# A change to a kernel

A Trainium2 kernel in Tile. Each change is traced through the code before it is run; then its result is given, and at the end why.

## The inputs

From the reference program:

~~~python
D_MODEL = 2048
BATCH = 1
SEQ = 512
DEPTH = 1
DEC_BATCH = 8
DEC_SEQ = 4
PAST_LEN = 2048
PAGE_SIZE = 128
N_META = 16
WINDOW = 128
BLOCK = 128
A_HEADS = 16
A_KV_HEADS = 4
A_GROUP = A_HEADS // A_KV_HEADS
A_HEAD_DIM = 64
A_ROT_DIM = A_HEAD_DIM // 4
A_ROPE_THETA = 500000.0
A_WIDTH = A_HEADS * A_HEAD_DIM
A_KV_WIDTH = A_KV_HEADS * A_HEAD_DIM
R_HEADS = 8
R_KEY_DIM = 128
R_VAL_DIM = 256
R_QK_WIDTH = R_HEADS * R_KEY_DIM
R_V_WIDTH = R_HEADS * R_VAL_DIM
R_ROPE_THETA = 10000.0
R_CHUNK = 128
EPS = 1e-6
GN_EPS = 1e-5
NEG_INF = -1e30
SPLITS = (A_WIDTH, A_KV_WIDTH, A_KV_WIDTH, A_WIDTH, R_QK_WIDTH, R_QK_WIDTH, R_V_WIDTH, R_V_WIDTH, D_MODEL, D_MODEL)
SPLIT_POINTS = tuple(int(s) for s in np.cumsum(SPLITS)[:-1])
IN_WIDTH = sum(SPLITS)
kernel_name = "hybrid_swa_sink_retention_meta_step"
_first_inputs = setup_inputs
_narrow_inputs = setup_inputs
~~~

The reference program's inputs, by name, type and shape:

~~~text
x_prompt: float32 [1, 512, 2048]
x_sample: float32 [8, 4, 2048]
cache_win_k: float32 [1, 8, 128, 4, 64]
cache_win_v: float32 [1, 8, 128, 4, 64]
state_ret: float32 [1, 8, 8, 128, 256]
meta_tokens: float32 [16, 2048]
norm_gain: float32 [1, 2048]
w_in: float32 [1, 2048, 12800]
q_norm_gain: float32 [1, 64]
k_norm_gain: float32 [1, 64]
attn_sinks: float32 [1, 16]
ret_gn_gain: float32 [1, 2048]
ret_gn_bias: float32 [1, 2048]
w_branch_attn: float32 [1, 1024, 2048]
w_branch_ret: float32 [1, 2048, 2048]
w_out: float32 [1, 2048, 2048]
~~~

## The kernel

This version passes the check below. Parts that the changes do not touch are left out, as marked.

~~~python
from contextlib import ExitStack
import numpy as np
import concourse.bass as bass
import concourse.tile as tile
from concourse import mybir
from concourse._compat import with_exitstack
F32 = mybir.dt.float32
F32R = mybir.dt.float32r
AF = mybir.ActivationFunctionType
ALU = mybir.AluOpType
AX = mybir.AxisListType
P = 128
D = 2048
NK = 16
SEQ = 512
NS = 32
NM = 16
TF = 560
TC = 544
NEG = -1e30
RH = 8
LG = np.log(1.0 - np.exp(np.linspace(np.log(1.0 / 32), np.log(1.0 / 512), RH))).astype(np.float32)
C_QA, C_KA, C_VA, C_ZA = 0, 1024, 1280, 1536
C_QR, C_KR, C_VR, C_ZR, C_GA, C_GR = 2560, 3584, 4608, 6656, 8704, 10752
def rope_angles(pos, rot, theta):
    half = rot // 2
    arg = np.float32(-np.log(theta) * 2.0) * np.arange(half, dtype=np.float32) / np.float32(rot)
    inv = np.exp(arg.astype(np.float64))
    ang = pos.astype(np.float32)[:, None] * inv.astype(np.float32)[None, :]
    a = ang.astype(np.float64)
    return np.cos(a).astype(np.float32), np.sin(a).astype(np.float32)
def shape_tables():
    f = np.float32
    t = {}
    t["c_ident"] = np.eye(P, dtype=f)
    pos = np.concatenate([16 + np.arange(SEQ), 2048 + np.tile(np.arange(4), 8), np.arange(NM)])
# ... lines 37 to 51 left out
    for b in range(8):
        for g in range(4):
            for r in range(32):
                row = 32 * g + r
                tt = r % 4
                if r >= 16:
                    sm[b, row] = 0
                    continue
                sm[b, row, :128] = np.where(np.arange(128) > tt, 0, NEG)
                sm[b, row, 128 + 4 * b:128 + 4 * b + tt + 1] = 0
# ... lines 62 to 76 left out
    for b in range(8):
        for t1 in range(4):
            for t2 in range(t1 + 1):
                col = 32 * (b % 4) + 4 * (b // 4) + t1
                for r in range(3):
                    sd[:, 32 * r + 4 * b + t2, col] = np.exp((t1 - t2) * lg) * ks
    t["c_sdec"] = sd.astype(f)
    wk = np.zeros((P, 2, RH), np.float64)
    wk[:, 0] = np.exp((127.0 - np.arange(P))[:, None] * lg[None]) * ks
    wk[:96, 1] = np.exp((3.0 - np.arange(96) % 4)[:, None] * lg[None]) * ks
    wk[96:112, 1] = np.exp((15.0 - np.arange(16))[:, None] * lg[None]) * ks
    mb = ((np.arange(P)[:, None] % 32) // 4 == np.arange(8)[None, :]) & (np.arange(P) < 96)[:, None]
    t["c_small"] = np.concatenate([wk.reshape(P, 16), mb], 1).astype(f)
    return t
TABLES = shape_tables()
@with_exitstack
def hybrid_step(ctx: ExitStack, tc: tile.TileContext, A, O):
    nc = tc.nc
    NSLOT = 45
    W_AHEAD = 3
    NACT = 3
    LAG = 2
    D2, D3, D4, DQ = 3, 5, 4, 7
    ctx.enter_context(tc.manual_schedule())
    const = ctx.enter_context(tc.tile_pool(name="const", bufs=1))
    slotp = ctx.enter_context(tc.tile_pool(name="slotp", bufs=NSLOT))
    spl = ctx.enter_context(tc.tile_pool(name="spl", bufs=4))
    k4 = ctx.enter_context(tc.tile_pool(name="k4", bufs=6))
    sm = ctx.enter_context(tc.tile_pool(name="sm", bufs=3))
    dram = ctx.enter_context(tc.tile_pool(name="dram", bufs=1, space=bass.MemoryType.DRAM))
    st_setup, st_att, st_ret = ExitStack(), ExitStack(), ExitStack()
    pmain = ctx.enter_context(tc.tile_pool(name="pmain", bufs=2, space=bass.MemoryType.PSUM))
    psetup = st_setup.enter_context(tc.tile_pool(name="psetup", bufs=4, space=bass.MemoryType.PSUM))
    att = st_att.enter_context(tc.tile_pool(name="att", bufs=1))
    pools = {}
    def slot(dt=F32, name="slot"):
        return slotp.tile([P, TF], dt, tag="slot", name=name)
    def t4(dt=F32, name="t4"):
        return k4.tile([P, 1024], dt, tag="k4", name=name)
    def psb(name="psb"):
        return pools["side"].tile([P, 512], F32, tag="ps", name=name)
    def psmain(name="pm"):
        return pmain.tile([P, 2, 512], F32, tag="pm", name=name)
    def cst(shape, name, src=None, dt=F32):
        t = const.tile(shape, dt, name=name)
        if src is not None:
            nc.sync.dma_start(t, src)
        return t
    def tr(out, in_, n=P):
        nc.tensor.transpose(out, in_, ident[:n, :n])
    def split(hi, lo, src, eng=nc.vector):
        nc.scalar.activation(out=hi, in_=src, func=AF.Copy)
        eng.tensor_tensor(out=lo, in0=src, in1=hi.bitcast(F32), op=ALU.subtract)
    def r3(ap, n):
        return ap.rearrange("p (a n) -> p a n", n=n)
    a_scr = dram.tile([8, P, TC], F32, name="a_scr")
    m_scr = dram.tile([NK, P, TC], F32, name="m_scr")
    g_scr = dram.tile([NK, P, TC], F32, name="g_scr")
    r_scr = dram.tile([NK, P, TC], F32, name="r_scr")
    s_scr = dram.tile([NK, P, TC], F32, name="s_scr")
# ... lines 137 to 142 left out
    def load_x(i, cs=range(4)):
        for c in cs:
            t = slot(name="xin")
            nc.sync.dma_start(t[:, :512], xp[i][:, c * 512:c * 512 + 512])
            xparts[i].append(t[:, :512])
    ident = const.tile([P, P], F32, name="ident")
    gains_r = const.tile([48, P], F32, name="gains_r")
    def load_ext():
        xparts[4] = []
        for c in range(2):
            t = t4(name="xext")
            cs = slice(c * 1024, c * 1024 + 1024)
            nc.sync.dma_start(t[0:NS], A["x_sample"].rearrange("b t d -> (b t) d")[:, cs])
            nc.sync.dma_start(t[NS:48], A["meta_tokens"][:, cs])
            xparts[4] += [t[:48, :512], t[:48, 512:1024]]
    def rsqrt(out, in_, scale, eps, n):
        p = in_.shape[0]
        nc.vector.tensor_scalar(out=out, in0=in_, scalar1=scale, scalar2=eps, op0=ALU.mult, op1=ALU.add)
        nc.gpsimd.tensor_tensor(out=out, in0=out, in1=nhalf[:p, :n], op=ALU.pow)
    gains = cst([P, 48], "gains")
# ... lines 163 to 166 left out
    def sq(i, c):
        n = P if i < 4 else 48
        junk = att.tile([P, 512], F32, name="xjunk", bufs=2)
        x = xparts[i][c]
        if c % 2 == 0:
            nc.scalar.activation(out=junk[:n, :512], in_=x, func=AF.Square, accum_out=ss[:n, i, c:c + 1])
        else:
            nc.vector.scalar_tensor_tensor(out=junk[:n, :512], in0=x, scalar=1.0, in1=x, op0=ALU.mult,
                                           op1=ALU.mult, accum_out=ss[:n, i, c:c + 1])
    def rstd_side():
        dg = slot(name="diag")
        nc.vector.tensor_tensor(out=r3(dg[:, :512], P), in0=ident.unsqueeze(1).to_broadcast([P, 4, P]),
                                in1=xrs[:, 0:4].unsqueeze(2).to_broadcast([P, 4, P]), op=ALU.mult)
        nc.vector.tensor_scalar(out=dg[:48, 512:], in0=ident[:48, :48], scalar1=xrs[:48, 4:5], scalar2=None, op0=ALU.mult)
        yield 4
        pr = psb("prow"), psb("prowx")
        nc.tensor.matmul(pr[0], ones, dg[:, :512])
        nc.tensor.matmul(pr[1][:, :48], ones[:48], dg[:48, 512:])
        nc.scalar.activation(out=rrow[:, :512], in_=pr[0], func=AF.Copy)
        nc.scalar.activation(out=rrow[:, 512:], in_=pr[1][:, :48], func=AF.Copy)
    XH, XL = [], []
    def make_x(k, half):
# ... lines 189 to 191 left out
        px = psetup.tile([P, 512], F32, tag="px", name="px")
        c0, c1 = (0, 256) if half == 0 else (256, TF)
# ... lines 194 to 202 left out
    def start(j0, j1):
        load_x(0)
        nc.sync.dma_start(ident, A["c_ident"])
        for i, nm in enumerate(("norm_gain", "ret_gn_gain", "ret_gn_bias")):
            nc.sync.dma_start(gains_r[16 * i:16 * i + 16], A[nm].rearrange("o (k p) -> (o k) p", p=P))
        load_x(1, range(0, 2))
        run_load(j0, 0)
        load_x(1, range(2, 4))
        run_load(j0, 1)
        load_x(2)
        load_ext()
        load_x(3)
        run_load(j1, 0)
        run_load(j1, 1)
        for t, src in late_loads:
            nc.sync.dma_start(t, src)
        for c in range(4):
            sq(0, c)
        pg = psetup.tile([P, 512], F32, tag="px", name="pg")
        tr(pg[:, :48], gains_r, 48)
        nc.vector.tensor_copy(gains, pg[:, :48])
        for k in range(3):
            make_x(k, 0)
        run_split(j0, 0)
        plan = ({1: "10 11", 4: "12 13", 12: "20", 13: "21", 14: "22", 15: "23"},
                {1: "40 41", 3: "42 43", 6: "30", 8: "31", 10: "32", 12: "33"})
        j0.cuts = ((0, 256), (256, TF))
        for k in range(NK):
            if k + 3 < NK:
                make_x(k + 3, 0)
            for o in plan[0].get(k, "").split():
                sq(int(o[0]), int(o[1]))
            if k >= LAG:
                run_mm(j0, k - LAG, (0,))
            if k in (1, 5, 8):
                run_split(j0, {1: 1, 5: 2, 8: 3}[k])
        for k in range(3):
            make_x(k, 1)
            if k < LAG:
                run_mm(j0, k + NK - LAG, (0,))
        for k in range(NK):
            run_mm(j0, k, (1,))
            if k + 3 < NK:
                make_x(k + 3, 1)
            for o in plan[1].get(k, "").split():
                sq(int(o[0]), int(o[1]))
            if k % 4 == 3:
                run_split(j1, k // 4, nc.gpsimd)
        nc.vector.tensor_reduce(out=xrs, in_=ss, axis=AX.X, op=ALU.add)
        rsqrt(xrs, xrs, 1.0 / D, 1e-6, 5)
        st_setup.close()
        pools["side"] = ctx.enter_context(tc.tile_pool(name="pside", bufs=4, space=bass.MemoryType.PSUM))
        side_add(rstd_side(), 12)
        j0.evac(None)
    late_loads = []
    def lcst(shape, name, src, pool=const):
        t = pool.tile(shape, F32, name=name)
        late_loads.append((t, src))
        return t
    mask = lcst([P, 288], "mask", A["c_mask"], pool=att)
    arope = lcst([P, 2, 5, 1, 16], "arope", A["c_arope"].rearrange("p (s a o d) -> p s a o d", s=2, a=5, o=1), pool=att)
    small = lcst([P, 24], "small", A["c_small"])
    qkg = att.tile([P, 2, 1, 64], F32, name="qkg")
    late_loads.append((qkg[:, 0], A["q_norm_gain"].unsqueeze(0).to_broadcast([P, 1, 64])))
    late_loads.append((qkg[:, 1], A["k_norm_gain"].unsqueeze(0).to_broadcast([P, 1, 64])))
    sinkb = lcst([P, 16], "sinkb", A["attn_sinks"].to_broadcast([P, 16]))
    sinkr = att.tile([P, 1], F32, name="sinkr")
    sel = lcst([16, P], "sel", A["c_sel"], pool=att)
    sinkc = lcst([16, 1], "sinkc", A["attn_sinks"].rearrange("o h -> h o"), pool=att)
    class Job:
        def __init__(self, w, c0, nk, rhs, n, evac, pre=None, need=None, kdone=None):
            self.w, self.c0, self.nk, self.rhs, self.n, self.evac = w, c0, nk, rhs, n, evac
            self.pre, self.need, self.kdone, self.cuts = pre, need, kdone, None
            self.ps = None
            self.nsteps = nk // 4
    def run_load(job, hf):
        if hf == 0:
            job.raw, job.wsp = {}, {}
            if job.pre:
                job.pre()
        raw = t4(name="wraw")
        nk, n = (2, 512) if job in outs else (8, P)
        wv = job.w[hf * nk * P:(hf + 1) * nk * P, job.c0:job.c0 + n].rearrange("(k p) c -> p k c", p=P)
        nc.sync.dma_start(r3(raw, n), wv)
        job.raw[hf] = raw
    def run_split(job, s, eng=nc.vector):
        if job in outs:
            src = r3(job.raw[s // 2], 512)[:, s % 2]
            if s % 2:
                hi, lo = (late(F32R, "wspl")[:, :512] for _ in range(2))
            else:
                wt = spl.tile([P, 2, 512], F32R, tag="spl", name="wspl")
                hi, lo = wt[:, 0], wt[:, 1]
        else:
            src = r3(job.raw[s // 2], P)[:, 4 * (s % 2):4 * (s % 2) + 4]
            wt = spl.tile([P, 2, 4, P], F32R, tag="spl", name="wspl")
            hi, lo = wt[:, 0], wt[:, 1]
        split(hi, lo, src, eng)
        job.wsp[s] = hi, lo
        if s % 2 == 1 and job not in outs:
            job.raw.pop(s // 2)
    def run_mm(job, k, hs=(0, 1)):
        if k == 0 and not job.ps:
            job.ps = psmain("pproj")
        ps = job.ps
        cuts = job.cuts or ((0, job.n), (job.n, 2 * job.n))
        wh, wl = (w[:, k % 4] for w in job.wsp[k // 4])
        xh, xl = job.rhs(k)
        st, en = k == 0, k == job.nk - 1
        for w, x, a, e in ((wh, xh, st, False), (wh, xl, False, False), (wl, xh, False, en)):
            for h in hs:
                c0, c1 = cuts[h]
                nc.tensor.matmul(ps[:, h, :c1 - c0], w, x[:, c0:c1], start=a, stop=e)
    outs = []
    waiting, active = [], []
    clock = [0]
    def side_add(gen, delay=2):
        waiting.append([gen, clock[0] + delay])
    def side_step(nact=NACT, force=False):
        while waiting and len(active) < nact:
            active.append(waiting.pop(0))
        best = None
        for e in list(active):
            if e[1] <= clock[0] or force:
                if best is None or e[1] < best[1]:
                    best = e
                if not force:
                    break
        if best is None:
            return bool(active)
        try:
            d = next(best[0])
            best[1] = clock[0] + (d or 2)
        except StopIteration:
            active.remove(best)
        return True
    def side_drain(cond=lambda: False):
        while not cond() and (active or waiting):
            side_step(force=True)
    def run_jobs(jobs):
        steps = [(j, s) for j in jobs + outs for s in range(j.nsteps)]
        halves = [(j, h) for j in jobs + outs for h in range(j.nsteps // 2)]
        start(jobs[0], jobs[1])
        loaded, done_ = 4, 8
        for i, (j, s) in enumerate(steps):
            if i < 4:
                continue
            ahead = min(i + W_AHEAD, len(steps) - 1)
            while done_ <= ahead:
                while loaded < min(done_ // 2 + 3, len(halves)):
                    run_load(*halves[loaded])
                    loaded += 1
                run_split(*steps[done_])
                done_ += 1
            if j in outs:
                out_step(j, s)
                continue
            if s == 0 and j.need:
                side_drain(j.need)
            for k in range(4 * s, 4 * s + 4):
                run_mm(j, k)
                if j.kdone:
                    j.kdone(k)
                if k == j.nk - 1:
                    j.evac(r3ps(j))
                clock[0] += 1
                side_step()
    def r3ps(job):
        return job.ps[:, :, :job.n]
    def xr(k):
        return XH[k], XL[k]
    def evac_copy(ps, dst, n):
        nc.scalar.activation(out=r3(dst[:, :2 * n], n), in_=ps, func=AF.Copy)
    def evac_norm(ps, dst, n):
        nc.vector.tensor_tensor(out=r3(dst[:, :2 * n], n), in0=ps, in1=r3(rrow[:, :2 * n], n), op=ALU.mult)
    KH, KL = [None] * 4, [None] * 4
    done = {}
    rt = {}
    kxT = att.tile([P, 2, 48], F32, name="kxT")
    V4 = att.tile([P, 1024], F32, name="v4a")
    V4v = r3(V4, 256)
    vx = att.tile([48, 256], F32, name="vx")
    vz = att.tile([P, 4, 2, 64], F32, name="vz")
    nc.gpsimd.memset(vz, 0.0)
    vms = att.tile([P, 4, P], F32R, name="vms")
    qz = att.tile([P, 1024], F32, name="qz")
    qzv = qz.rearrange("p (b g c) -> p b g c", b=8, g=4)
    nc.gpsimd.memset(qz, 0.0)
    szs = att.tile([P, 8, 32], F32, name="szs")
    def to_tokens(raw, next_):
        kt = att.tile([P, 5, P], F32, tag="kt", name="kt", bufs=2)
        pa, pb = psb("pta"), psb("ptb")
        for i in range(4):
            tr(pa[:, i * P:i * P + P], raw[:, i * P:i * P + P])
        w = next_
        tr(pb[:w, :P], raw[:, SEQ:SEQ + w])
        nc.gpsimd.memset(kt[:, 4], 1.0)
        nc.vector.tensor_tensor(out=kt[:, 0:4], in0=r3(pa, P), in1=xrs[:, 0:4].unsqueeze(2).to_broadcast([P, 4, P]),
                                op=ALU.mult)
        nc.vector.tensor_scalar(out=kt[:w, 4], in0=pb[:w, :P], scalar1=xrs[:w, 4:5], scalar2=None, op0=ALU.mult)
        return kt
    def norm_rope(kt, which):
        kv = kt.rearrange("p a (h d) -> p (a h) d", d=64)
        k4d = kt.rearrange("p a (h d) -> p a h d", d=64)
        sq = att.tile([P, 10, 64], F32, tag="sq", name="sq", bufs=1)
        nc.scalar.activation(out=sq, in_=kv, func=AF.Square)
        rs = sm.tile([P, 10, 1], F32, name="rs")
        rs2 = rs.rearrange("p a o -> p (a o)")
        nc.vector.tensor_reduce(out=rs2, in_=sq, axis=AX.X, op=ALU.add)
        rsqrt(rs2, rs2, 1.0 / 64, 1e-6, 10)
        yield 6
        nc.vector.tensor_tensor(out=kv, in0=kv, in1=rs.to_broadcast([P, 10, 64]), op=ALU.mult)
        nc.vector.tensor_tensor(out=kv, in0=kv, in1=qkg[:, which].to_broadcast([P, 10, 64]), op=ALU.mult)
        t1 = att.tile([P, 5, 2, 16], F32, name="rt1")
        t2 = att.tile([P, 5, 2, 16], F32, name="rt2")
        cc = arope[:, 0].to_broadcast([P, 5, 2, 16])
        nc.vector.tensor_tensor(out=t1, in0=k4d[:, :, :, 0:16], in1=cc, op=ALU.mult)
        for a, b in ((0, 8), (8, 0)):
            s = arope[:, 1, :, :, a:a + 8].to_broadcast([P, 5, 2, 8])
            nc.vector.tensor_tensor(out=t2[:, :, :, a:a + 8], in0=k4d[:, :, :, b:b + 8], in1=s, op=ALU.mult)
        nc.vector.tensor_tensor(out=k4d[:, :, :, 0:16], in0=t1, in1=t2, op=ALU.add)
    def k_side(n, raw):
        kt = to_tokens(raw, 48)
        yield 3
        yield from norm_rope(kt, 1)
# ... lines 428 to 437 left out
        for j in range(2):
            kh, kl = (att.tile([P, TF], F32R, tag="kk", name=q, bufs=8) for q in ("kh", "kl"))
# ... lines 440 to 450 left out
        for b in range(8):
            nc.sync.dma_start(O["win_k_sample"][0, b, 124:128, 2 * n:2 * n + 2, :],
                         kt[4 * b:4 * b + 4, 4].rearrange("p (h d) -> p h d", d=64))
    def v_side(n, raw):
        pa, pb = psb("pva"), psb("pvb")
        for i in range(4):
# ... lines 457 to 475 left out
    def pair_side(i, raw, get_sz):
# ... lines 477 to 485 left out
        Q = []
# ... lines 487 to 502 left out
    def block_side(i, blk, Q, st, get_sz):
        g = i // 2
        nkeys = 272 if blk else 144
        c0 = 144 * (blk - 1) if blk else 0
# ... lines 507 to 510 left out
        mx = sm.tile([P, 2], F32, name="mx")
        sums = sm.tile([P, 2], F32, name="sums")
# ... lines 513 to 521 left out
        nmx = sm.tile([P, 2], F32, name="nmx")
        es = sm.tile([P, 2], F32, name="es")
# ... lines 524 to 535 left out
        pc = sm.tile([P, 4, 2, NM], F32, tag="s512", name="pc", bufs=9)
# ... lines 537 to 543 left out
        PT = slot(name="PT")
# ... lines 545 to 553 left out
        for src, rh in ((V4v[:, max(blk - 1, 0), gs], 0), (V4v[:, blk, gs], P)):
# ... lines 555 to 577 left out
    def sample_load(b2):
        t, m = att.tile([P, 1024], F32, name="kvc", bufs=2), slot(name="smk")
        tv = t.rearrange("p (s b d) -> p s b d", s=2, b=2)
        for q, nm in enumerate(("k", "v")):
            nc.sync.dma_start(tv[:, q], A["cache_win_" + nm][0, 2 * b2:2 * b2 + 2].rearrange("b p h d -> p b (h d)"))
        mv = r3(m[:, :352], 176)
        nc.sync.dma_start(mv, A["c_smask"][2 * b2:2 * b2 + 2].rearrange("b p n -> p b n"))
        return tv[:, 0], tv[:, 1], mv
    smp = []
    def sample_side():
# ... lines 588 to 593 left out
        for b in range(8):
# ... lines 595 to 611 left out
            mx = sm.tile([P, 1], F32, name="smx")
            sums = sm.tile([P, 1], F32, name="ssum")
            nmx = sm.tile([P, 1], F32, name="snmx")
            es = sm.tile([P, 1], F32, name="ses")
# ... lines 616 to 628 left out
            PT = slot(name="sPT")
# ... lines 630 to 648 left out
        oas = att.tile([P, 8, 8, 4], F32, tag="oas", name="oas", bufs=1)
# ... lines 650 to 665 left out
        pools["ret"] = st_ret.enter_context(tc.tile_pool(name="ret", bufs=1))
        for i in range(2):
            rt["qp", i] = pools["ret"].tile([P, 4, 32], F32, name=f"qpad{i}")
            rt["qd", i] = pools["ret"].tile([P, 2, 4, 32], F32, name=f"qpd{i}")
            nc.gpsimd.memset(rt["qp", i], 0.0)
            nc.gpsimd.memset(rt["qd", i], 0.0)
        for i in range(3):
            rt["rep", i] = pools["ret"].tile([P, P], F32, name=f"rep{i}")
            nc.gpsimd.memset(rt["rep", i], 0.0)
        done["ret"] = True
    def copy_windows():
        for nm in ("k", "v"):
            nc.sync.dma_start(O[f"win_{nm}_sample"][0, :, 0:124], A[f"cache_win_{nm}"][0, :, 4:128])
    w_in = A["w_in"][0]
    def job_raw(c0, n, after):
        def ev(ps):
            t = slot(name="raw")
            if job.cuts:
                for h, (a, b) in enumerate(job.cuts):
                    nc.scalar.activation(out=t[:, a:b], in_=job.ps[:, h, :b - a], func=AF.Copy)
            else:
                evac_copy(ps, t, n)
            side_add(after(t), 3)
        job = Job(w_in, c0, NK, xr, n, ev)
        return job
    szt = {}
    def job_silu(c0, store):
        def ev(ps):
            t = slot(name="sz")
            evac_norm(ps, t, 272)
            nc.scalar.activation(out=t[:, :TC], in_=t[:, :TC], func=AF.Silu)
            store(t)
        return Job(w_in, c0, NK, xr, 272, ev)
    def job_gate(c0, scr, alloc=slot):
        def ev(ps):
            t = alloc(name="sg")
            evac_norm(ps, t, 272)
            nc.scalar.activation(out=t[:, :TC], in_=t[:, :TC], func=AF.Sigmoid)
            nc.sync.dma_start(scr, t[:, :TC])
        return Job(w_in, c0, NK, xr, 272, ev)
    jobs = []
    for n in range(2):
        jobs.append(job_raw(C_KA + n * P, 280, lambda t, n=n: k_side(n, t)))
    for n in range(2):
        jobs.append(job_raw(C_VA + n * P, 280, lambda t, n=n: v_side(n, t)))
    def mark(fn):
        jobs[-1].evac = (lambda e: (lambda ps: (e(ps), fn())))(jobs[-1].evac)
    for i in range(8):
# ... lines 714 to 719 left out
    def load_rope():
        rt["c"], rt["s"] = slot(name="rcos"), slot(name="rsin")
        nc.sync.dma_start(rt["c"][:, :TF], A["c_rcos"])
        nc.sync.dma_start(rt["s"][:, :TF], A["c_rsin"])
        for q in "cs":
            nc.gpsimd.tensor_tensor(out=rt[q][:, :TF], in0=rt[q][:, :TF], in1=rrow, op=ALU.mult)
    mark(load_rope)
    def job_rope(c0, n, store):
        def ev(ps):
            o, t = slot(name="rot"), slot(name="rtmp")
            c, s = r3(rt["c"][:, :2 * n], n), r3(rt["s"][:, :2 * n], n)
            ov, tv = r3(o[:, :2 * n], n), r3(t[:, :2 * n], n)
            nc.vector.tensor_tensor(out=ov, in0=ps, in1=c, op=ALU.mult)
            nc.vector.tensor_tensor(out=tv[0:64], in0=ps[64:128], in1=s[64:128], op=ALU.mult)
            nc.vector.tensor_tensor(out=tv[64:128], in0=ps[0:64], in1=s[0:64], op=ALU.mult)
            nc.gpsimd.tensor_tensor(out=o[:, :2 * n], in0=o[:, :2 * n], in1=t[:, :2 * n], op=ALU.add)
            store(o)
        return Job(w_in, c0, NK, xr, n, ev)
    def ret_side(h, R):
# ... lines 739 to 743 left out
        def r512(dt=F32, name="r512"):
            return rp_.tile([P, P], dt, tag="r512", name=name, bufs=7)
        def r1k(dt=F32, name="r1k"):
            return rp_.tile([P, 256], dt, tag="r1k", name=name, bufs=15)
        def r2k(dt=F32, name="r2k"):
            return rp_.tile([P, 512], dt, tag="r2k", name=name, bufs=7)
# ... lines 750 to 760 left out
        for t, src in zip(reps, (kT, R["v"][0], R["v"][1])):
# ... lines 762 to 801 left out
        kwm = rp_.tile([P, 1024], F32R, name="kwm")
# ... lines 803 to 805 left out
        Vh, Vl = t4(F32R, "rvh"), rp_.tile([P, 1024], F32R, name="rvl", bufs=1)
# ... lines 807 to 832 left out
        def split_state(c):
            Sh[c], Sl[c] = r1k(F32R, "Sh"), r1k(F32R, "Sl")
            split(Sh[c], Sl[c], S[c])
# ... lines 836 to 841 left out
        for c2 in range(2):
# ... lines 843 to 849 left out
            for c in (2 * c2, 2 * c2 + 1):
                S[c + 1] = r1k(name="S")
                nc.vector.scalar_tensor_tensor(out=S[c + 1], in0=S[c], scalar=g128,
                                               in1=pu[:, (c % 2) * 256:(c % 2) * 256 + 256],
                                               op0=ALU.mult, op1=ALU.add)
            for c in (2 * c2 + 1, 2 * c2 + 2):
                if c < 4:
# ... lines 857 to 859 left out
        pos = psb("rso")
        nc.tensor.matmul(pos[:, :256], itr, vst, start=True, stop=False, skip_group_check=True)
        for b in range(8):
            r = 32 * (b % 4)
            nc.tensor.matmul(pos[r:r + 8, :256], qpd[:, b // 4, b % 4, 0:8], Sts[b // 4][:, b % 4], start=False,
                             stop=b >= 4, skip_group_check=True)
        yield 3
        for b2 in range(4):
            pu = psb("rsu")
            for b in (2 * b2, 2 * b2 + 1):
                nc.tensor.matmul(pu[:, (b % 2) * 256:(b % 2) * 256 + 256], kwv[:, b], vst)
            sv = Sts[b2 // 2][:, 2 * (b2 % 2):2 * (b2 % 2) + 2]
            nc.vector.scalar_tensor_tensor(out=sv, in0=sv, scalar=g4, in1=r3(pu, 256), op0=ALU.mult, op1=ALU.add)
            yield 2
            if b2 % 2 == 1:
                bs = slice(4 * (b2 // 2), 4 * (b2 // 2) + 4)
                nc.sync.dma_start(O["ret_sample"][0, bs, h].rearrange("b p e -> p b e"), Sts[b2 // 2])
        on = rp_.tile([P, 1024], F32, name="on")
        onv = r3(on, 256)
        ons = r1k(name="ons")
        def gnorm(srcs, dsts):
            k = len(srcs)
            st = sm.tile([P, 2, 6], F32, name="gst")
            mv = sm.tile([P, 2, 2], F32, name="gmv")
            rs = sm.tile([P, 2], F32, name="grs")
            for i, s in enumerate(srcs):
                nc.vector.bn_stats(out=st[:, i], in_=s)
                nc.vector.bn_aggr(out=mv[:, i], in_=st[:, i])
            rsqrt(rs[:, :k], mv[:, :k, 1], 1.0, 1e-5, k)
            yield
            for i, s in enumerate(srcs):
                nc.vector.tensor_scalar(out=dsts[i], in0=s, scalar1=mv[:, i, 0:1], scalar2=rs[:, i:i + 1],
                                        op0=ALU.subtract, op1=ALU.mult)
        yield from gnorm([pos[:, :256]], [ons])
        for c2 in range(2):
            po = psb("ro")
            for c in (2 * c2, 2 * c2 + 1):
                cs = slice(c * P, c * P + P)
                o = po[:, (c % 2) * 256:(c % 2) * 256 + 256]
                for q, (w, x) in enumerate(((innh, Vhv[:, c]), (innh, Vlv[:, c]), (innl, Vhv[:, c]),
                                            (qdh, Sh[c]), (qdh, Sl[c]), (qdl, Sh[c]))):
                    nc.tensor.matmul(o, w[:, cs], x, start=q == 0, stop=q == 5)
            yield from gnorm([po[:, :256], po[:, 256:512]], [onv[:, 2 * c2], onv[:, 2 * c2 + 1]])
            yield 2 + 3 * c2
        for n in range(2):
# ... lines 905 to 908 left out
            tr(pts[:, :P], ons[:, n * P:n * P + P])
            rp = slot(name="rprime")
            gg, gb = gains[:, 16 + kt_:17 + kt_], gains[:, 32 + kt_:33 + kt_]
            nc.scalar.activation(out=rp[:, :512], in_=pt, func=AF.Identity, scale=gg, bias=gb)
            ptv = pts[:, :P].rearrange("p (b a t) -> p a b t", b=4, t=4)
            nc.vector.tensor_scalar(out=rp[:, 512:TC].rearrange("p (a b t) -> p a b t", a=2, t=4), in0=ptv[:, 0:2],
                                    scalar1=gg, scalar2=gb, op0=ALU.mult, op1=ALU.add)
            nc.gpsimd.tensor_tensor(out=rp[:, :TC], in0=rp[:, :TC], in1=sz[n][:, :TC], op=ALU.mult)
            nc.sync.dma_start(r_scr[kt_], rp[:, :TC])
            yield
        done["r", h] = True
        if h == RH - 1:
            yield 1
            st_ret.close()
            pools["late"] = ctx.enter_context(tc.tile_pool(name="late", bufs=19))
            done["late"] = True
    for h in range(RH):
        R = {"v": {}, "z": {}}
        jobs.append(job_rope(C_KR + h * P, 280, lambda t, R=R: R.__setitem__("k", t)))
        jobs.append(job_rope(C_QR + h * P, 272, lambda t, R=R: R.__setitem__("q", t)))
        for n in range(2):
            jobs.append(job_silu(C_ZR + (2 * h + n) * P, lambda t, R=R, n=n: R["z"].__setitem__(n, t)))
        for n in range(2):
            def ev(ps, R=R, n=n, h=h):
                t = slot(name="rvraw")
                evac_norm(ps, t, 280)
                R["v"][n] = t
                if n == 1:
                    side_add(ret_side(h, R))
            jobs.append(Job(w_in, C_VR + (2 * h + n) * P, NK, xr, 280, ev))
    RHI, RLO, AH, AL = [], [], [], []
    def late(dt=F32, name="late"):
        return pools["late"].tile([P, TC], dt, tag="late", name=name)
    def load_split(scr, n, hs, ls, cond, alloc=slot):
        while not cond():
            yield
        ahead = []
        for k in range(n + 2):
            if k < n:
                t = slot(name="ld")
                nc.sync.dma_start(t[:, :TC], scr[k])
                ahead.append(t)
                yield
            if k >= 2:
                t = ahead[k - 2]
                h, l = alloc(F32R, "fh"), alloc(F32R, "fl")
                split(h[:, :TC], l[:, :TC], t[:, :TC])
                hs.append(h)
                ls.append(l)
                yield
    for n in range(8, NK):
        jobs.append(job_gate(C_GA + n * P, s_scr[n]))
    mark(lambda: side_add(load_split(a_scr, 8, AH, AL, lambda: done.get("late"), late)))
    for n in range(NK):
        jobs.append(job_gate(C_GR + n * P, g_scr[n]))
    mark(lambda: side_add(load_split(r_scr, NK, RHI, RLO, lambda: True)))
    def job_ya(n):
        t = {}
        def pre():
            t[0] = slot(name="sga")
            nc.sync.dma_start(t[0][:, :TC], s_scr[n])
        def ev(ps):
            tv = r3(t[0][:, :TC], 272)
            nc.vector.tensor_tensor(out=tv, in0=ps, in1=tv, op=ALU.mult)
            nc.sync.dma_start(m_scr[n], t[0][:, :TC])
        return Job(A["w_branch_attn"][0], n * P, 8, lambda k: (AH[k], AL[k]), 272, ev, pre=pre,
                   need=lambda: len(AH) == 8)
    for n in range(NK):
        jobs.append(job_ya(n))
    M32 = []
    MH, ML, MS = [], [], []
    EARLY = 5
    def split_m(k):
        h, l = slot(F32R, "mh"), slot(F32R, "ml")
        split(h[:, :512], l[:, :512], M32[k][:, :512])
        if not MS:
            MS.append(slot(name="ms"))
        nc.gpsimd.tensor_copy(MS[0][:, 32 * k:32 * k + 32], M32[k][:, 512:TC])
        MH.append(h)
        ML.append(l)
    def job_yr(n):
        t = {}
        def pre():
            t["s"], t["m"] = t4(name="sgl"), late(name="m1l")
            nc.sync.dma_start(t["s"][:, :TC], g_scr[n])
            nc.sync.dma_start(t["m"][:, :TC], m_scr[n])
        def ev(ps):
            s, m = t["s"], t["m"]
            sv = r3(s[:, :TC], 272)
            nc.vector.tensor_tensor(out=sv, in0=ps, in1=sv, op=ALU.mult)
            nc.vector.tensor_tensor(out=m[:, :TC], in0=m[:, :TC], in1=s[:, :TC], op=ALU.add)
            M32.append(m)
            if n < EARLY or n == NK - 1:
                split_m(n)
        def kdone(k):
            RHI[k] = RLO[k] = None
            if k + EARLY < NK - 1:
                split_m(k + EARLY)
        return Job(A["w_branch_ret"][0], n * P, NK, lambda k: (RHI[k], RLO[k]), 272, ev, pre=pre,
                   need=lambda: len(RHI) == NK, kdone=kdone if n == NK - 1 else None)
    for n in range(NK):
        jobs.append(job_yr(n))
    banks = []
    xsm = A["x_sample"].rearrange("b t d -> (b t) d")
    ysm = O["y_sample"].rearrange("b t d -> (b t) d")
    def out_mm(j, blk, k):
        wh, wl = j.wsp[k]
        h, l = (m[k][:, blk * P:blk * P + P] for m in (MH, ML))
        for i, (x, w) in enumerate(((h, wh), (h, wl), (l, wh))):
            nc.tensor.matmul(j.banks[blk], x, w, start=k == 0 and i == 0, stop=k == NK - 1 and i == 2)
    def out_sample(j, k0):
        for g in range(4):
            k = k0 + g
            nc.tensor.matmul(j.banks[4][32 * g:32 * g + 32], MS[0][:, 32 * k:32 * k + 32],
                             r3(j.raw[k // 2], 512)[:, k % 2], start=k0 == 0, stop=k0 == NK - 4, skip_group_check=True)
            if g % 2:
                j.raw.pop(k // 2)
    def out_load(j):
        cs = slice(j.c0, j.c0 + 512)
        for blk in range(4):
            t = late(name="xres")
            nc.sync.dma_start(t[:, :512], A["x_prompt"][0, blk * P:blk * P + P, cs])
            j.x.append(t[:, :512])
        t = late(name="xs")
        nc.sync.dma_start(t[:NS, :512], xsm[:, cs])
        j.x.append(t[:NS, :512])
    def out_evac(j, blk):
        cs = slice(j.c0, j.c0 + 512)
        o, x = j.banks[blk], j.x[blk]
        if blk < 4:
            n = 2 if j is outs[-1] and blk == 3 else 1
            for i in range(n):
                c = slice(i * 512 // n, (i + 1) * 512 // n)
                nc.vector.tensor_tensor(out=x[:, c], in0=o[:, c], in1=x[:, c], op=ALU.add)
                nc.sync.dma_start(O["y_prompt"][0, blk * P:blk * P + P, cs][:, c], x[:, c])
        else:
            for i in range(4):
                nc.vector.tensor_tensor(out=x, in0=o[32 * i:32 * i + 32], in1=x, op=ALU.add)
            nc.sync.dma_start(ysm[:, cs], x)
    def out_step(j, s):
        if not banks:
            side_drain()
            banks.extend(psb(f"pout{i}") for i in range(4))
            for i in range(2):
                t = psmain(name=f"pout{4 + i}")
                banks.extend(t[:, q] for q in range(2))
        if s == 0:
            j.x, j.banks = [], [banks[i] for i in ((0, 1, 2, 3, 4), (6, 7, 0, 1, 5), (2, 3, 6, 7, 4),
                                                   (0, 1, 2, 3, 5))[outs.index(j)]]
        if s == 6:
            out_load(j)
        last = j is outs[-1]
        if not last or s < NK - 4:
            for blk in range(4):
                out_mm(j, blk, s)
        if s % 4 == 3:
            out_sample(j, s - 3)
        if s == NK - 1:
            for blk in (4, 0, 1, 2, 3) if last else range(5):
                if last and blk < 4:
                    for k in range(NK - 4, NK):
                        out_mm(j, blk, k)
                out_evac(j, blk)
    for c in range(4):
        j = Job(A["w_out"][0], c * 512, NK, None, 0, None)
        j.nsteps = NK
        outs.append(j)
    run_jobs(jobs)
    side_drain()
_INS = ["x_prompt", "x_sample", "cache_win_k", "cache_win_v", "state_ret", "meta_tokens", "norm_gain", "w_in",
        "q_norm_gain", "k_norm_gain", "attn_sinks", "ret_gn_gain", "ret_gn_bias", "w_branch_attn",
        "w_branch_ret", "w_out"]
_OUTS = [("y_prompt", (1, 512, 2048)), ("y_sample", (8, 4, 2048)), ("win_k_prompt", (1, 1, 128, 4, 64)),
         ("win_v_prompt", (1, 1, 128, 4, 64)), ("ret_prompt", (1, 1, 8, 128, 256)),
         ("win_k_sample", (1, 8, 128, 4, 64)), ("win_v_sample", (1, 8, 128, 4, 64)),
         ("ret_sample", (1, 8, 8, 128, 256))]
def kernel(**inputs):
    import concourse.bacc as bacc
    from concourse.bass_utils import run_bass_kernel_spmd
    nc = bacc.Bacc("TRN2", target_bir_lowering=False, num_devices=1)
    arrays, ins, outs = {}, {}, {}
    for name in _INS:
        arrays[name] = np.ascontiguousarray(inputs[name])
    arrays.update(TABLES)
    for name, a in arrays.items():
        ins[name] = nc.dram_tensor(name, a.shape, mybir.dt.from_np(a.dtype), kind="ExternalInput").ap()
    for name, shape in _OUTS:
        outs[name] = nc.dram_tensor("o_" + name, shape, F32, kind="ExternalOutput").ap()
    with tile.TileContext(nc) as tc:
        hybrid_step(tc, ins, outs)
    r = run_bass_kernel_spmd(nc, [arrays], core_ids=[0])
    return tuple(r.results[0]["o_" + name] for name, _ in _OUTS)
~~~

## The check

Each version is built for the chip and then run in the instruction-level simulator with its race detector on. The run must end, and the outputs must be finite and agree with the reference within bounds. A version can fail by a data race, a semaphore race, a deadlock, NaN or inf, wrong values, a read of memory that it has not written, or a refusal by the build. The simulator fills memory that was never written with NaN and refuses most reads of bytes that still belong to an earlier tile. Tile gives a tile its slot at its first write; tiles of one tag take their slots in the order in which the code first writes them, while other ready work may be reordered; a deadlock over slots is found when the kernel is built.

## Change 1, to the kernel above

~~~diff
--- before.py
+++ after.py
@@ -93,6 +93,9 @@
 def hybrid_step(ctx: ExitStack, tc: tile.TileContext, A, O):
     nc = tc.nc
     NSLOT = 45
+    NLATE = 35
+    NRAW = 6
+    NSPL = 4
     W_AHEAD = 3
     NACT = 3
     LAG = 2
@@ -273,11 +276,96 @@
         def __init__(self, w, c0, nk, rhs, n, evac, pre=None, need=None, kdone=None):
             self.w, self.c0, self.nk, self.rhs, self.n, self.evac = w, c0, nk, rhs, n, evac
             self.pre, self.need, self.kdone, self.cuts = pre, need, kdone, None
-            self.ps = None
+            self.ps, self.raw = None, None
             self.nsteps = nk // 4
+    class Pair:
+        STEPS = ((1, 0, True), (6, 1, True), (5, 2, True), (7, 1, False), (2, 0, False), (4, 1, False), (3, 2, False))
+        nsteps = 7
+        count = [0]
+        def __init__(self, w, c0, nk, rhs, n, evac, pre=None, need=None):
+            self.w, self.c0, self.nk, self.rhs, self.n, self.evac = w, c0, nk, rhs, n, evac
+            self.pre, self.need = pre, need
+            self.raw, self.wsp = {}, {}
+            self.y = None
+    pair_banks = []
+    def pair_load(job, q):
+        f, k = ((0, 0), (1, 0), (1, 1), (0, 1))[q]
+        kh = job.nk // 2
+        t = t4(name="wraw")
+        wv = job.w[k * kh * P:(k + 1) * kh * P, job.c0 + f * P:job.c0 + f * P + P].rearrange("(k p) c -> p k c", p=P)
+        nc.sync.dma_start(r3(t[:, :kh * P], P), wv)
+        job.raw[q] = t[:, :kh * P]
+    def wsum(out, a, b):
+        nc.vector.tensor_tensor(out=out, in0=a, in1=b, op=ALU.add)
+    def pair_split(job, s):
+        n = job.nk // 2 * P
+        r = job.raw
+        if s == 0:
+            r["x"] = t4(name="wsum")[:, :n]
+            wsum(r["x"], r[0], r[1])
+            src = r[0]
+        elif s == 1:
+            wsum(r[0], r["x"], r[2])
+            src = r[0]
+        elif s == 2:
+            wsum(r[1], r[1], r[2])
+            src = r.pop(1)
+        elif s == 3:
+            src = r.pop("x")
+        elif s == 4:
+            wsum(r[0], r[0], r[3])
+            src = r.pop(3)
+        elif s == 5:
+            src = r.pop(2)
+        else:
+            src = r.pop(0)
+        hi, lo = (spl.tile([P, 1024], F32R, tag="spl", name="wspl")[:, :n] for _ in range(2))
+        split(hi, lo, src)
+        job.wsp[s] = r3(hi, P), r3(lo, P)
+    def pair_step(job, s):
+        if s == 0:
+            if not pair_banks:
+                for i in range(2):
+                    t = psmain(name=f"pp{i}")
+                    pair_banks.extend(t[:, q] for q in range(2))
+            c = 3 * Pair.count[0]
+            Pair.count[0] += 1
+            job.ps = [pair_banks[(c + i) % 4][:, :job.n] for i in range(3)]
+            job.y = job.pre()
+        n = job.n
+        form, bank, fresh = Pair.STEPS[s]
+        wh, wl = job.wsp.pop(s)
+        kh = job.nk // 2
+        for k in range(kh):
+            xh, xl = job.rhs(form, k)
+            for i, (w, x) in enumerate(((wh, xh), (wh, xl), (wl, xh))):
+                nc.tensor.matmul(job.ps[bank], w[:, k], x, start=fresh and k == 0 and i == 0,
+                                 stop=k == kh - 1 and i == 2, skip_group_check=True)
+            if k % 2:
+                clock[0] += 1
+                side_step()
+        a, b, d = job.ps
+        (y0a, y0b), (y1a, y1b) = ((y[:, :n], y[:, n:2 * n]) for y in job.y)
+        if s == 0:
+            nc.scalar.activation(out=y1a, in_=a, func=AF.Copy)
+        elif s == 1:
+            nc.vector.tensor_tensor(out=y0b, in0=b, in1=y1a, op=ALU.add)
+        elif s == 3:
+            nc.vector.tensor_tensor(out=y1b, in0=b, in1=y1a, op=ALU.add)
+            nc.vector.scalar_tensor_tensor(out=y1b, in0=d, scalar=-1.0, in1=y1b, op0=ALU.mult, op1=ALU.subtract)
+        elif s == 4:
+            nc.scalar.activation(out=y0a, in_=a, func=AF.Copy)
+        elif s == 5:
+            nc.vector.scalar_tensor_tensor(out=y1a, in0=b, scalar=-1.0, in1=y1a, op0=ALU.mult, op1=ALU.subtract)
+        elif s == 6:
+            nc.vector.tensor_tensor(out=y0b, in0=d, in1=y0b, op=ALU.add)
+        if s in job.evac:
+            job.evac[s]()
     def run_load(job, hf):
+        if isinstance(job, Pair):
+            return pair_load(job, hf)
         if hf == 0:
-            job.raw, job.wsp = {}, {}
+            job.raw, job.wsp = job.raw or {}, {}
             if job.pre:
                 job.pre()
         raw = t4(name="wraw")
@@ -286,6 +374,8 @@
         nc.sync.dma_start(r3(raw, n), wv)
         job.raw[hf] = raw
     def run_split(job, s, eng=nc.vector):
+        if isinstance(job, Pair):
+            return pair_split(job, s)
         if job in outs:
             src = r3(job.raw[s // 2], 512)[:, s % 2]
             if s % 2:
@@ -341,19 +431,46 @@
             side_step(force=True)
     def run_jobs(jobs):
         steps = [(j, s) for j in jobs + outs for s in range(j.nsteps)]
-        halves = [(j, h) for j in jobs + outs for h in range(j.nsteps // 2)]
+        loads = [(j, h) for j in jobs + outs for h in range(4 if isinstance(j, Pair) else j.nsteps // 2)]
         start(jobs[0], jobs[1])
         loaded, done_ = 4, 8
+        def held(job, s):
+            return 2 if isinstance(job, Pair) else (s + 1) % 2 if job in outs else 1
+        def load_more():
+            nonlocal loaded
+            while loaded < len(loads):
+                job = loads[loaded][0]
+                live = sum(len(j.raw) for j in seen if j.raw)
+                if isinstance(job, Pair) or job in outs:
+                    spare = any(isinstance(j, Pair) and j.raw and not j.begun for j in seen + [job])
+                    if live + spare >= NRAW:
+                        return
+                elif live >= 3:
+                    return
+                if job not in seen:
+                    job.begun = False
+                    job.raw = {}
+                    seen.append(job)
+                run_load(*loads[loaded])
+                loaded += 1
+        seen = [jobs[0], jobs[1]]
         for i, (j, s) in enumerate(steps):
             if i < 4:
                 continue
-            ahead = min(i + W_AHEAD, len(steps) - 1)
-            while done_ <= ahead:
-                while loaded < min(done_ // 2 + 3, len(halves)):
-                    run_load(*halves[loaded])
-                    loaded += 1
+            while done_ <= min(i + W_AHEAD, len(steps) - 1):
+                if sum(held(*steps[q]) for q in range(i, done_ + 1)) > NSPL:
+                    break
+                load_more()
                 run_split(*steps[done_])
+                steps[done_][0].begun = True
                 done_ += 1
+                load_more()
+            seen[:] = [q for q in seen if q.raw or not getattr(q, "begun", True)]
+            if isinstance(j, Pair):
+                if s == 0 and j.need:
+                    side_drain(j.need)
+                pair_step(j, s)
+                continue
             if j in outs:
                 out_step(j, s)
                 continue
@@ -920,7 +1037,7 @@
         if h == RH - 1:
             yield 1
             st_ret.close()
-            pools["late"] = ctx.enter_context(tc.tile_pool(name="late", bufs=19))
+            pools["late"] = ctx.enter_context(tc.tile_pool(name="late", bufs=NLATE))
             done["late"] = True
     for h in range(RH):
         R = {"v": {}, "z": {}}
@@ -961,7 +1078,41 @@
     mark(lambda: side_add(load_split(a_scr, 8, AH, AL, lambda: done.get("late"), late)))
     for n in range(NK):
         jobs.append(job_gate(C_GR + n * P, g_scr[n]))
-    mark(lambda: side_add(load_split(r_scr, NK, RHI, RLO, lambda: True)))
+    mark(lambda: side_add(load_forms(r_scr, 8, RF)))
+    free_slots = [NSLOT - 8]
+    def ftile(dt, name):
+        if free_slots[0]:
+            free_slots[0] -= 1
+            return slot(dt, name)
+        return late(dt, name)
+    RF = []
+    def load_forms(scr, nkh, forms):
+        h = 272
+        for k in range(nkh):
+            t1, t2 = slot(name="ld"), slot(name="ld")
+            nc.sync.dma_start(t1[:, :TC], scr[k])
+            nc.sync.dma_start(t2[:, :TC], scr[k + nkh])
+            yield 2 if k else 8
+            u, t = slot(name="fu"), slot(name="ft")
+            b11, b12, b21, b22 = t1[:, :h], t1[:, h:TC], t2[:, :h], t2[:, h:TC]
+            nc.vector.tensor_tensor(out=u[:, :h], in0=b11, in1=b12, op=ALU.subtract)
+            nc.vector.scalar_tensor_tensor(out=u[:, h:TC], in0=u[:, :h], scalar=-1.0, in1=b22, op0=ALU.mult,
+                                           op1=ALU.subtract)
+            nc.vector.tensor_tensor(out=t[:, :h], in0=b22, in1=b12, op=ALU.subtract)
+            nc.vector.scalar_tensor_tensor(out=t[:, h:TC], in0=u[:, h:TC], scalar=-1.0, in1=b21, op0=ALU.mult,
+                                           op1=ALU.subtract)
+            yield 2
+            f = {}
+            one = ftile(F32R, "f1")
+            split(one[:, :h], one[:, h:TC], b11)
+            f[1] = one[:, :h], one[:, h:TC]
+            for src, (p, q) in ((t2, (2, 3)), (u, (5, 6)), (t, (7, 4))):
+                hi, lo = ftile(F32R, "fh"), ftile(F32R, "fl")
+                split(hi[:, :TC], lo[:, :TC], src[:, :TC])
+                f[p] = hi[:, :h], lo[:, :h]
+                f[q] = hi[:, h:TC], lo[:, h:TC]
+                yield 2
+            forms.append(f)
     def job_ya(n):
         t = {}
         def pre():
@@ -977,37 +1128,50 @@
         jobs.append(job_ya(n))
     M32 = []
     MH, ML, MS = [], [], []
-    EARLY = 5
+    def mtile(name):
+        return slot(F32R, name)
     def split_m(k):
-        h, l = slot(F32R, "mh"), slot(F32R, "ml")
+        h, l = mtile("mh"), mtile("ml")
         split(h[:, :512], l[:, :512], M32[k][:, :512])
         if not MS:
             MS.append(slot(name="ms"))
         nc.gpsimd.tensor_copy(MS[0][:, 32 * k:32 * k + 32], M32[k][:, 512:TC])
         MH.append(h)
         ML.append(l)
-    def job_yr(n):
+    def job_yr(q):
         t = {}
         def pre():
-            t["s"], t["m"] = t4(name="sgl"), late(name="m1l")
-            nc.sync.dma_start(t["s"][:, :TC], g_scr[n])
-            nc.sync.dma_start(t["m"][:, :TC], m_scr[n])
-        def ev(ps):
-            s, m = t["s"], t["m"]
-            sv = r3(s[:, :TC], 272)
-            nc.vector.tensor_tensor(out=sv, in0=ps, in1=sv, op=ALU.mult)
-            nc.vector.tensor_tensor(out=m[:, :TC], in0=m[:, :TC], in1=s[:, :TC], op=ALU.add)
-            M32.append(m)
-            if n < EARLY or n == NK - 1:
-                split_m(n)
-        def kdone(k):
-            RHI[k] = RLO[k] = None
-            if k + EARLY < NK - 1:
-                split_m(k + EARLY)
-        return Job(A["w_branch_ret"][0], n * P, NK, lambda k: (RHI[k], RLO[k]), 272, ev, pre=pre,
-                   need=lambda: len(RHI) == NK, kdone=kdone if n == NK - 1 else None)
-    for n in range(NK):
-        jobs.append(job_yr(n))
+            t["y"] = [late(name="y") for _ in range(2)]
+            return t["y"]
+        def fetch():
+            t["s"], t["m"] = [slot(name="sgl") for _ in range(2)], [late(name="m1l") for _ in range(2)]
+            for i in range(2):
+                nc.sync.dma_start(t["s"][i][:, :TC], g_scr[2 * q + i])
+                nc.sync.dma_start(t["m"][i][:, :TC], m_scr[2 * q + i])
+        def finish(i):
+            y, m = t["y"][i][:, :TC], t["m"][i][:, :TC]
+            nc.vector.tensor_tensor(out=y, in0=y, in1=t["s"][i][:, :TC], op=ALU.mult)
+            nc.vector.tensor_tensor(out=m, in0=m, in1=y, op=ALU.add)
+            M32.append(t["m"][i])
+        def first():
+            finish(1)
+            if q == NK // 2 - 1:
+                for k in range(8, NK - 2):
+                    split_m(k)
+        def last():
+            finish(0)
+            M32[-2:] = M32[:-3:-1]
+            if q == NK // 2 - 1:
+                split_m(NK - 2)
+                split_m(NK - 1)
+        def some():
+            if q == NK // 2 - 1:
+                for k in range(8):
+                    split_m(k)
+        return Pair(A["w_branch_ret"][0], 2 * q * P, NK, lambda p, k: RF[k][p], 272,
+                    {2: fetch, 4: some, 5: first, 6: last}, pre=pre, need=lambda: len(RF) == 8)
+    for q in range(NK // 2):
+        jobs.append(job_yr(q))
     banks = []
     xsm = A["x_sample"].rearrange("b t d -> (b t) d")
     ysm = O["y_sample"].rearrange("b t d -> (b t) d")
@@ -1085,7 +1249,7 @@
 def kernel(**inputs):
     import concourse.bacc as bacc
     from concourse.bass_utils import run_bass_kernel_spmd
-    nc = bacc.Bacc("TRN2", target_bir_lowering=False, num_devices=1)
+    nc = bacc.Bacc("TRN2", target_bir_lowering=False, num_devices=1, dynamic_dma_scratch_size=1024)
     arrays, ins, outs = {}, {}, {}
     for name in _INS:
         arrays[name] = np.ascontiguousarray(inputs[name])
~~~

### Trace

1. The hunks, in order.
 - Constants `NLATE=35`, `NRAW=6`, `NSPL=4`.
 - A `Pair` class: seven products over three of four `pm` banks, with loads on tag `k4` and splits on tag `spl`.
 - `run_load` and `run_split` dispatch to it, and `run_jobs` gets `held` and `load_more`.
 - Pool `late` goes from 19 to 35 buffers.
 - `load_forms` replaces the second `load_split`: 56 form tiles, 37 in `slot` and 19 in `late`.
 - `job_yr` is rewritten with `y`, `sgl`, `m1l`, and `split_m` moves to the last pair.
 - `dynamic_dma_scratch_size=1024`.

2. Are the operand forms right? With h=272: `u[:, :h]` = b11-b12; `u[:, h:]` = -u-b22 = b12-b11-b22; `t[:, :h]` = b22-b12; `t[:, h:]` = -(b12-b11-b22)-b21 = b11-b12+b22-b21. The keys map 1=b11, 2=b21, 3=b22, 5 and 6 = the halves of `u`, 7 and 4 = the halves of `t`. All are finite and written before their splits.

3. Weights: q=0..3 load A11, A21, A22, A12.
 - Splits s0..s6 give A11; A11+A21+A22; A21+A22; A11+A21; A12; A22; the sum of all four.
 - At s=4 `wsum(r[0], r[0], r[3])` comes before `src = r.pop(3)`, so A12 itself is used and the sum stays in `r[0]` for s6.

4. Outputs. Call the products M=A11·b11, N6, N5, N7, A12·b21, N4, N3.
 - y0a = M + A12·b21, which is the wanted value.
 - y0b = M+N6+N5+N3: the A11 coefficient is b12-b11-b22+b22+b11 = b12, A12 gives b22, A21 and A22 cancel. Correct.
 - y1b = -(N5+N6+N7+M): A21 gives b12, A22 gives b22, A11 cancels.
 - y1a = -(N6+N7+N4+M): A21 gives b11, A22 gives b21, A11 cancels.
 
 y1a still holds M when s1 and s3 read it, and s5 replaces it last.

5. Accumulation in PSUM. `start=fresh and k == 0 and i == 0` is true on each bank's first product only (s0, s1, s2). The later products (s3, s4, s5, s6) start nothing and add. The Trainium skill's PSUM page says a matmul without `first_mm` adds where the bit is set, that `last_mm` has no effect, and that a synchronised mid-group read is allowed. Each bank hosts one group at a time; 272 fp32 fit one bank. Banks run 0,1,2, then 3,0,1, then 2,3,0. A reused bank's fresh write comes after the previous pair's read, and both are accesses to one tile, so they are ordered. Each vector instruction has at most one PSUM input.

6. Order of the results. `first` appends block 2q+1 and `last` appends 2q; `M32[-2:] = M32[:-3:-1]` swaps them. In pair 7, `some` splits 0..7, `first` 8..13 (14 entries exist before it), `last` 14 and 15 after the swap. Every index is right.

7. `k4`, six buffers. Fresh pair B: q0..q3 make live 4; spare 1 admits C's q0, live 5; then 5+1 stops. s0 adds `x`: 6. s2 pops one (5, with C unbegun: stop); s3 pops `x`, C q1 enters; s4, s5 bring q2, q3; s6 brings D's q0. C's s0 finds r0 and r1. In the outs, raws 0..3 suffice for splits through s=6 before `out_sample` at s=3. The count never exceeds 6.

8. `spl`, four buffers. A pair step holds 2, so `held` admits two pair steps; at pair 7's s6 it admits 2+1+0+1=4. Step i itself always fits.

9. `late`, 35 buffers. During the ya jobs: 16 AH/AL + 19 forms = 35. Pair 6 after s2: 19 forms + 12 m + 2 y + 2 new m = 35. Pair 7 at its start: 19+14+2 = 35. After its s2, eight late forms are dead: 11+14+2+2 = 29. It fits exactly.

10. `slot` in the last pair. At `some`, forms (2,3) and (7,4) remain: 20+1=21; plus `sgl` 2 and 17 new is 40. At `first`: 11+17+1+12 = 41. Both are under 45.

11. `slot` during the ya jobs. Forms 37, `ld` 2, `u`, `t` make 41. `load_more` keeps three raws, so job m runs with `sga` for m..m+4: five until its evacuation. Form k=6 writes `u` and `t` at clock 68 from the first ya step, which is job 8, k=4: 46 live in code order, one above 45. Does that close a cycle? The late one is `t`, first written by a vector subtraction. The slot it wants comes from job 8's `sga`, whose remaining accesses are the in-place multiply and the store. Those are not first writes, and job 8's weights, AH/AL and PSUM tile are all in place already. The stated rule fixes first-write order within a tag and lets other ready work go ahead, so the multiply can precede `t`. Were the vector order rigid, the multiply would sit behind `t` and the build would deadlock. Form k=7 at clock 78 (job 9, k=6) is alike. This remains the open risk.

12. Space, per partition: slot 45×2240=100800, spl 16384, k4 24576, late 35×2176=76160: 217920. `pc` 9×512=4608; the other visible `sm` tags, padded, about 1344; const, with `rrow` and `ones` inferred from use, about 4228. Total about 228100 against 229376-1024=228352. Some const and pool lines, and where `att` closes, are left out, so this cannot be completed; the printed part fits. No printed DMA uses the GpSimd queue, so the small scratch starves none of them.

13. Data flow. `r_scr`, `g_scr` and `m_scr` are written by earlier traced DMAs into DRAM tiles. `need` requires `len(RF) == 8`, so all forms exist before pair 0.

14. Weighing: algebra, banks, indices, `k4`, `spl` and `late` close. The chief doubt is the 46th `slot` tile, closed if the in-place multiply in `ev` of `job_ya` may move ahead; next is the thin SBUF margin. The riskiest new access is the resumed accumulation at s3..s6, closed by `start=fresh and ...`. The forecast is a pass, with a build deadlock as the main alternative.

Verdict before the run: it passes the check (chance of passing: 68 in 100).

### Result

The version deadlocked.

~~~text
DeadlockException: Deadlock detected!
Tile ft_16955 (needed by I-16958, InstTensorTensor from kernel.py::1101) is waiting for a slot of tag 'slot' of pool 'slotp' (bufs=45); all of that tag's slots are held by f1_16368, f1_16469, f1_16567, f1_16675, f1_16773, f1_16874, fh_16371, fh_16390, fh_16406, fh_16472, fh_16488, fh_16514, fh_16570, fh_16596, fh_16612, fh_16678, fh_16694, fh_16713, fh_16776, fh_16795, fh_16811, fh_16877, fl_16372, fl_16391, fl_16407, fl_16473, fl_16489, fl_16515, fl_16571, fl_16597, fl_16613, fl_16679, fl_16695, fl_16714, fl_16777, fl_16796, fl_16812, fu_16954, ld_16935, ld_16936, sga_16585, sga_16664, sga_16 [cut]
Tile pproj_17073 (needed by I-17074, InstMatmult from kernel.py::405) is waiting for a slot of tag 'pm' of pool 'pmain' (bufs=2); all of that tag's slots are held by pproj_16912, pproj_16994.
If the tiles on a line above must be live at the same time, raise bufs= for their tag or give some of them another tag.
  line 1261, in kernel: with tile.TileContext(nc) as tc:
~~~

## Trying a fix

Step 11 found it: `ft_16955` is its 46th tile. The first line's 45 holders, cut at the end, fit 37 forms, `ld_16935`, `ld_16936`, `fu_16954` and five `sga`; the second line's `pproj_17073` is a consequence. `sga` must be taken later; 42 then suffice.

~~~diff
--- before.py
+++ after.py
@@ -1116,13 +1116,14 @@
     def job_ya(n):
         t = {}
-        def pre():
-            t[0] = slot(name="sga")
-            nc.sync.dma_start(t[0][:, :TC], s_scr[n])
+        def kdone(k):
+            if k == 0:
+                t[0] = slot(name="sga")
+                nc.sync.dma_start(t[0][:, :TC], s_scr[n])
         def ev(ps):
             tv = r3(t[0][:, :TC], 272)
             nc.vector.tensor_tensor(out=tv, in0=ps, in1=tv, op=ALU.mult)
             nc.sync.dma_start(m_scr[n], t[0][:, :TC])
-        return Job(A["w_branch_attn"][0], n * P, 8, lambda k: (AH[k], AL[k]), 272, ev, pre=pre,
-                   need=lambda: len(AH) == 8)
+        return Job(A["w_branch_attn"][0], n * P, 8, lambda k: (AH[k], AL[k]), 272, ev,
+                   need=lambda: len(AH) == 8, kdone=kdone)
     for n in range(NK):
         jobs.append(job_ya(n))
~~~

Each `sga` now lives from its own job's k=0 to its store, so `slot` holds at most 37+4+1=42 in code order, and `load_forms` no longer needs a later multiply. The last pair's 41 is unchanged. `late` stays exactly full at 35 and `k4` at 6, and no space is added. The load is issued before `ev` reads it. A second fault in a full pool or in left-out lines remains possible. Chance of passing: 84 in 100.

The patched version passed the check.

The run confirms that taking `sga` at k=0 of its own job breaks the cycle in the build; the patched version was not run on a chip. It cures the fault and keeps the form tiles and the pair jobs. It gives up fetching `s_scr` several jobs ahead. "`sga` must be taken later" is too strong: a lower bound than `elif live >= 3` for these jobs also means fewer `sga` at once.

## Why change 1 failed

The rule is that a first write that waits for a slot holds up the later work of its own engine when the code fixes the order. Here the code opens with `tc.manual_schedule()`, and the message fits that reading: the multiply in `ev` of `job_ya` did not move ahead of the blocked subtraction.

Before the change, the `load_split` of `r_scr` held at most 33 tiles of `slot` in code order: 32 forms and the last `ld`. That left 12 for the `sga` tiles taken ahead in `pre`.

On a chip. The build stops while the instructions are being ordered, so no program exists and nothing reaches a chip.

The trace in hindsight. Step 11 reached the exact place and then argued against it, though it kept the risk open. It even wrote that a rigid vector order would deadlock. Against this it had set "the multiply can precede `t`", reading the permission that other ready work may be reordered as a promise that it would be.

What was left unchecked is the opening line `ctx.enter_context(tc.manual_schedule())`. The forms live on until the pair jobs, and the `ld` tiles and `fu` until instructions that follow the first write of `t`, so only an `sga` could free a buffer. Step 14 then ranked the deadlock as an alternative when it should have been the forecast. The failing build stopped before the like case at k=7; the patched version went through it.

To carry over. When a change under `manual_schedule` brings a tag's live count above `bufs`, find the instruction that frees a buffer; if it sits on the same engine behind the blocked first write, or waits for work that does, forecast a deadlock and do not count on reordering.
